# A change to a kernel

A Trainium2 kernel in raw Bass. Each change is traced through the code before it is run; then its result is given, and at the end why.

## The inputs

From the reference program:

~~~python
D_MODEL = 2048
BATCH = 1
SEQ = 256
DEPTH = 2
PLE_DIM = 256
N_BRANCH = 3
BRANCH_W = D_MODEL // 2
W_A = BRANCH_W
S5_GROUP = 16
S5_GROUPS = W_A // S5_GROUP
S5_STATE = 64
S5_DT_MIN = 0.001
S5_DT_MAX = 0.1
W_B = BRANCH_W
HY_ORDER = 2
HY_EMB = 33
HY_FF = 64
HY_DECAY_TARGET = 0.01
HY_FAST_DECAY = 0.3
HY_SLOW_DECAY = 1.5
MLA_HEADS = BRANCH_W // 128
MLA_NOPE = 128
MLA_ROPE = 64
MLA_V = 128
MLA_Q_LORA = D_MODEL // 4
MLA_KV_LORA = D_MODEL // 4
W_C = MLA_HEADS * MLA_V
ROPE_BASE = 10000.0
Q_BLOCK = 128
LN_EPS = 1e-5
RMS_EPS = 1e-6
DEEPNORM_ALPHA = (2 * DEPTH) ** 0.25
DEEPNORM_BETA = (8 * DEPTH) ** -0.25
SPLIT_SIZES = (W_A, W_A, 3 * W_B, W_B, MLA_Q_LORA, MLA_KV_LORA, MLA_ROPE, W_C,
               N_BRANCH * D_MODEL, D_MODEL)
N_IN = sum(SPLIT_SIZES)
kernel_name = "hybrid_s5_hyena_mla_deepnorm_encoder"
~~~

The reference program's inputs, by name, type and shape:

~~~text
x: float32 [1, 256, 2048]
p: float32 [2, 1, 256, 256]
positions: int32 [1, 256]
w_in: float32 [2, 2048, 16448]
s5_lambda_re: float32 [2, 2, 64, 64]
s5_lambda_im: float32 [2, 2, 64, 64]
s5_log_dt: float32 [2, 2, 64]
s5_b_re: float32 [2, 2, 64, 64, 16]
s5_b_im: float32 [2, 2, 64, 64, 16]
s5_c_re: float32 [2, 2, 64, 16, 64]
s5_c_im: float32 [2, 2, 64, 16, 64]
s5_d: float32 [2, 1024]
s5_w_glu: float32 [2, 1024, 1024]
s5_b_glu: float32 [2, 1024]
hy_conv_w: float32 [2, 3, 3072]
hy_conv_b: float32 [2, 3072]
hy_w1: float32 [2, 33, 64]
hy_b1: float32 [2, 64]
hy_w2: float32 [2, 64, 64]
hy_b2: float32 [2, 64]
hy_freq: float32 [2, 2, 64]
hy_w3: float32 [2, 64, 4096]
hy_b3: float32 [2, 4096]
hy_bias: float32 [2, 2, 1024]
mla_q_norm: float32 [2, 512]
mla_w_uq: float32 [2, 512, 1536]
mla_kv_norm: float32 [2, 512]
mla_w_ukv: float32 [2, 512, 2048]
w_lift: float32 [2, 3, 1024, 2048]
w_out: float32 [2, 2048, 2048]
w_ple: float32 [2, 256, 2048]
ln_g: float32 [2, 2048]
ln_b: float32 [2, 2048]
~~~

## The kernel

This version passes the check below. Parts that the changes do not touch are left out, as marked.

~~~python
import math
from contextlib import ExitStack
import numpy as np
import concourse.bass as bass
from concourse import mybir
F32 = mybir.dt.float32
F32R = mybir.dt.float32r
I32 = mybir.dt.int32
ALU = mybir.AluOpType
ACT = mybir.ActivationFunctionType
AX = mybir.AxisListType.X
P = 128
T = 256
D = 2048
DT = D // P
DEPTH = 2
W = 1024
WT = W // P
# ... lines 19 to 21 left out
DIRS = 2
PAIRS = 4
COLS = WT * DIRS * PAIRS
CHUNKS = 4
CW = 512
STEP = 4
HOPS = T // STEP
SEG = HOPS + 2
# ... lines 30 to 37 left out
SCALE = 192 ** -0.5
# ... lines 39 to 48 left out
B_AX = 0
B_S5 = B_AX + 8
# ... lines 51 to 61 left out
B_OUT = B_WPLE + 1
assert B_OUT + 16 == BLOCKS and all(b % 2 == 0 for b in (B_S5, B_LIFT0, B_LIFT, B_PLE, B_OUT0, B_OUT))
UNSPLIT = (11, 12, 14)
SPLITS = BLOCKS - UNSPLIT[2]
NEXT = BLOCKS
# ... lines 67 to 73 stand in the diff
    "hyc":  [4, 4, 6, 4, 18, 18, 18, 18],
    "lift": [4, 4, 4, 4, 0, 0, 0, 0],
    "ple":  [5, 5, 8, 8, 2, 2, 2, 2],
# ... lines 77 to 83 stand in the diff
def nth(layer, stage, bank, n):
    before = sum(FILLS[s][bank] for s in STAGES[:STAGES.index(stage)])
    return layer * PER_LAYER[bank] + (before + 1) + n
def read_out(layer, stage, bank, n):
    return nth(layer, stage, bank, n) + 1
def columns(*parts):
    at, out = 0, {}
# ... lines 91 to 94 left out
LP, LP_N = columns(("lam_re", COLS), ("lam_im", COLS), ("log_dt", COLS), ("d", WT), ("b_glu", WT),
                   ("conv_w0", 24), ("conv_w1", 24), ("conv_w2", 24), ("conv_b", 24), ("hy_bias", 16),
# ... lines 97 to 103 stand in the diff
    def did(self, ins):
        ins.then_inc(self.sem, 1)
        self.n += 1
    def wait(self, back=0):
        self.eng.wait_ge(self.sem, self.base + (self.n - back))
# ... lines 109 to 118 left out
def trunk(nc, x, blocks, lp, ln, bc, w1, w2, b3, decay, feats, pT, pos, angles, consts, out):
    with ExitStack() as ctx:
        def sb(name, cols, parts=P, dt=F32):
            return ctx.enter_context(nc.sbuf_tensor(name, [parts, cols], dt))
        def sem(name):
            return ctx.enter_context(nc.semaphore(name))
# ... lines 125 to 128 left out
        CON = sb("CON", CP_N)
        PAR = sb("PAR", LP_N)
        LNP = sb("LNP", 2 * DT)
        ANG = sb("ANG", 2)
# ... lines 133 to 139 stand in the diff
        def area(at, n):
            return ARENA[:, at * T:(at + n) * T]
# ... lines 142 to 145 left out
        def split(ap, n):
            return ap.rearrange("p (n w) -> p n w", n=n)
        def con(name):
            return CON[:, CP[name][0]:CP[name][1]]
# ... lines 150 to 158 left out
        ident, ones, half_pi, token4 = con("ident"), con("ones"), ANG[:, 1:2], con("token4")
# ... lines 160 to 164 left out
        U4 = area(73, 8)
# ... lines 166 to 176 stand in the diff
        LRAW, GRAW = area(65, 3)[:, 0:640], area(68, 3)[:, 0:640]
# ... lines 178 to 209 left out
        def tiles(buf, at, n, w=T):
            return buf[:, at:at + n * w].rearrange("p (n w) -> p n w", w=w)
        bank = [ctx.enter_context(nc.psum_tensor(f"bank{b}", [P, CW], F32)) for b in range(8)]
# ... lines 213 to 219 left out
        psum_free = [sem(f"psum_free{b}") for b in range(8)]
        x_loaded = [sem(f"x_loaded{i}") for i in range(GROUPS)]
        consts_loaded, pos_loaded, params_loaded, bc_loaded = sem("consts_loaded"), sem("pos_loaded"), sem("params_loaded"), sem("bc_loaded")
        setup_step, zeroed, b3_free = sem("setup_step"), sem("zeroed"), sem("b3_free")
        late_loaded = sem("late_loaded")
        b3_loaded, b3_cleared = sem("b3_loaded"), sem("b3_cleared")
        dec_loaded, dec_free = sem("dec_loaded"), sem("dec_free")
# ... lines 227 to 236 stand in the diff
        gelu_ready, z_ready, glu_done = sem("gelu_ready"), sem("z_ready"), sem("glu_done")
# ... lines 238 to 246 left out
        var_ready, res_ready = sem("var_ready"), sem("res_ready")
# ... lines 248 to 253 stand in the diff
                return layer * (BLOCKS // 2) + (BLOCKS // 2 + 1)
            return layer * (BLOCKS // 2) + (block_ // 2 + 1) + turn * (per // 2)
        def split_number(layer, block_, turn=0, per=0):
# ... lines 257 to 271 left out
        def make_wh(act, half, layer, *which):
            act.wait_ge(w_loaded[slot(which[0], half)], load_number(layer, *which) * 16)
            for q in (2 * half, 2 * half + 1):
                act.wait_ge(parts_used[q], split_number(layer, *which))
                nc.scalar.activation(wh[q], raw(which[0], q), ACT.Copy).then_inc(wh_ready[q], 1)
# ... lines 277 to 287 left out
        def _(sp):
            flat = blocks.rearrange("l b h p n -> (l b h) p n")
# ... lines 290 to 295 left out
            with sp.Fori(1, DEPTH * HALVES // RING) as turn:
                for s in range(RING):
                    sp.wait_ge(w_used[s], turn * 2)
                    sp.dma_start(slots[s], flat[turn * RING + s]).then_inc(w_loaded[s], 16)
            for s in range(2):
                sp.wait_ge(w_used[s], DEPTH * HALVES // RING * 2)
                sp.dma_start(slots[s], flat[s]).then_inc(w_loaded[s], 16)
            for i in range(GROUPS):
                for b in (2 * i, 2 * i + 1):
                    sp.wait_ge(psum_free[b], read_out(DEPTH - 1, "out", b, 1))
# ... lines 306 to 308 left out
        def _(pool):
# ... lines 310 to 312 left out
            pool.dma_start(PAR[:], lp[0]).then_inc(params_loaded, 16)
            pool.wait_ge(x_loaded[GROUPS - 1], 16)
            pool.dma_start(CON[:], consts).then_inc(consts_loaded, 16)
            pool.sem_inc(y4_free, 1)
            with pool.Fori(0, DEPTH) as layer:
                pool.wait_ge(xh_ready, layer * GROUPS + GROUPS)
# ... lines 319 to 342 stand in the diff
                pool.dma_start(FE[0:33, :], feats).then_inc(late_loaded, 16)
                for c in range(CHUNKS):
                    if c:
                        pool.wait_ge(psum_free[7], read_out(layer, "hyc", 7, hyc((c - 1) // 2, "taps", (c - 1) % 2, 7)))
                    else:
                        pool.wait_ge(b3_cleared, layer + 1)
                    pool.sem_inc(b3_free, 1)
                    for d in range(2):
                        pool.dma_start(B3[64 * d:64 * d + 1, :], b3[layer, c, d:d + 1, :]).then_inc(b3_loaded, 16)
                    if c == 0:
                        pool.wait_ge(psum_full[5], nth(layer, "mla", 5, 8))
                    elif c == 2:
                        pool.wait_ge(psum_free[7], read_out(layer, "hyc", 7, hyc(0, "inv", 1, 7)))
                    pool.sem_inc(dec_free, 1)
# ... lines 357 to 359 left out
                pool.dma_start(PAR[:], lp[layer + 1]).then_inc(params_loaded, 16)
                pool.dma_start(PTI, pT[layer]).then_inc(late_loaded, 16)
                pool.wait_ge(late_loaded, layer * 64 + 64)
        def round_phase(dve, st, src, k, r, last=None):
# ... lines 364 to 375 left out
        def _(dve):
# ... lines 377 to 425 left out
            with dve.Fori(0, DEPTH) as layer:
# ... lines 427 to 505 left out
                for r in range(2):
                    for d in range(2):
                        for raw_, tab, n in ((LRAW, LE, 4), (GRAW, GT, 5)):
                            src = raw_[:, r * 5 * COLS:(r * 5 + n) * COLS].rearrange("p (k c d q) -> p d c q k", k=n, d=2, q=PAIRS)[:, d]
                            dst = tab.rearrange("p (c r d q k) -> p r d c q k", r=2, d=2, q=PAIRS, k=n)[:, r, d]
                            if (d == 0) == (n == 4):
                                src = src[:, :, :, ::-1]
# ... lines 513 to 517 left out
                v.memset(rts[:, 0:PAIRS, 0:1], 0.0)
                st.did(v.memset(rts[:, PAIRS:8, HOPS - 1:HOPS], 0.0))
# ... lines 520 to 526 stand in the diff
                with dve.Fori(0, WT) as ct:
                    st.enter(ct, DVE_S5_STEPS)
# ... lines 529 to 532 left out
                    wl_for = lambda j, q: make_wl_quarter(q, layer, B_S5 + j + 1, ct, 8)
# ... lines 534 to 546 left out
                    wl_for(0, 0)
                    st.did(v.tensor_tensor(terms(half(T2, 0), 4), br, l_i, ALU.mult))
# ... lines 549 to 569 stand in the diff
                    st.did(v.tensor_scalar(half(T2, 1), half(T2, 0), MAGIC, -MAGIC, ALU.add, ALU.add))
                    wl_for(1, 1)
                    add_block(0)
                    st.wait()
                    v.tensor_tensor(half(CS, 1), half(T2, 1), half(T2, 0), ALU.subtract).then_inc(frac_ready, 1)
                    st.did(v.tensor_tensor(terms(T1, 5), cr, g_r, ALU.mult))
                    dve.wait_ge(frac_ready, layer * WT + (ct + 1))
                    wl_for(1, 2)
# ... lines 578 to 625 stand in the diff
                    st.wait()
                    for d in range(2):
                        way = slice(None) if d == 0 else slice(None, None, -1)
                        seg = slice(d * T, (d + 1) * T)
# ... lines 630 to 642 left out
                    v.tensor_tensor(state(0), by_seg(half(V, 0)), by_seg(half(T2, 1)), ALU.subtract).then_inc(s_ready, 1)
                    wl_for(6, 2)
                    v.tensor_tensor(state(1), by_seg(half(T2, 0)), by_seg(half(V, 1)), ALU.add).then_inc(s_ready, 1)
                    wl_for(6, 3)
                    dve.wait_ge(s_ready, layer * (2 * WT) + (ct * 2 + 2))
                    wl_for(7, 0)
                    add_block(6)
                    for q in range(1, 4):
                        wl_for(7, q)
# ... lines 652 to 658 stand in the diff
                    free(v.tensor_scalar(rs, bank[4 + i][:, 0:T], 1 / 512, 1e-6, ALU.mult, ALU.add), 4 + i)
# ... lines 660 to 674 left out
                def rotate(x1, x2, n, o1, o2, t1, t2):
# ... lines 676 to 678 left out
                    st.did(v.tensor_tensor(o1, t1, t2, ALU.subtract)); st.wait()
# ... lines 680 to 984 left out
        def _(act):
# ... lines 986 to 992 left out
            for i in range(GROUPS):
                act.wait_ge(x_loaded[i], 16)
                a.activation(group(XH, i), group(RES, i), ACT.Copy).then_inc(xh_ready, 1)
            with act.Fori(0, DEPTH) as layer:
                st = Steps(act, act_step, layer, ACT_STEPS)
                full = lambda b, s, n: act.wait_ge(psum_full[b], nth(layer, s, b, n))
                out_of = lambda b, s, n: act.wait_ge(psum_free[b], read_out(layer, s, b, n))
                free = lambda ins, b: ins.then_inc(psum_free[b], 1)
# ... lines 1001 to 1004 left out
                a.activation(S[9], S[5], ACT.Tanh, scale=0.5).then_inc(tanh_ready, 1)
                a.activation(S[10], S[6], ACT.Sin, scale=0.5).then_inc(tanh_ready, 1)
                a.activation(S[11], S[8], ACT.Sin, bias=half_pi, scale=-0.5).then_inc(tanh_ready, 1)
                for m in range(WT):
# ... lines 1009 to 1012 left out
                    by_step = UP[m].rearrange("p (t c) -> p t c", t=STEP)
# ... lines 1014 to 1037 stand in the diff
                    split_high(0)
                    evict(0)
# ... lines 1040 to 1049 stand in the diff
                    st.did(a.activation(cos_, sin_, ACT.Abs))
                    a.activation(sin_, sin_, ACT.Sin, scale=-2 * PI_LOW)
# ... lines 1052 to 1054 left out
                    rts = RT.rearrange("p (n c) -> p n c", c=HOPS)
                    rate = lambda at: R4[:, bass.ds(ct * 8 + at, PAIRS)].unsqueeze(2).to_broadcast([P, PAIRS, HOPS - 1])
# ... lines 1057 to 1083 stand in the diff
                a.activation(SQ, PROJ[:, 24 * T:32 * T], ACT.Square).then_inc(sq_ready, 1)
                act.wait_ge(s_ready, layer * (2 * WT) + 2 * WT)
                for ct in range(WT):
                    act.wait_ge(y_loaded, layer * (128 * WT) + 128 * (ct + 1))
                    a.activation(Ut[:, ct, :].rearrange("p (c t) -> p c t", t=STEP),
                                 U4[:, ct * T:(ct + 1) * T].rearrange("p (t c) -> p c t", t=STEP), ACT.Gelu_apprx_tanh).then_inc(gelu_ready, 1)
# ... lines 1090 to 1230 left out
        def _(pe):
# ... lines 1232 to 1236 left out
            with pe.Fori(0, DEPTH) as layer:
                def take_bank(b, stage, n):
                    pe.wait_ge(psum_free[b], nth(layer, stage, b, n))
                def out_of(b, stage, n):
                    pe.wait_ge(psum_free[b], read_out(layer, stage, b, n))
                def done(ins, b):
                    ins.then_inc(psum_full[b], 1)
                pending = []
                def release(ins):
                    if pending:
                        ins.then_inc(*pending.pop(0))
# ... lines 1248 to 1305 left out
                def gated_block(stage, g, p, x, y, *which):
                    b = 0 if p < 4 else 2
                    if p in (0, 4):
# ... lines 1309 to 1315 stand in the diff
                            pe.wait_ge(w_used[slot(which[0], half)], load_number(layer, *which) * 2 + (i // 4 - 1))
                            if which[0] == B_AX:
# ... lines 1318 to 1323 stand in the diff
                        if i == 3:
                            ins.then_inc(parts_used[q], 1)
                        elif i < 7:
# ... lines 1327 to 1335 stand in the diff
                settle()
# ... lines 1337 to 1420 stand in the diff
                    take_bank(4 + i, "mla", 0)
# ... lines 1422 to 1426 left out
                for k in range(WT):
                    w = unsplit(B_GLU + k // 2)
                    pe.wait_ge(gelu_ready, layer * WT + (k + 1))
                    for m in range(WT):
                        if k == 0 and m % 2 == 0:
                            take_bank(m // 2, "glu", 0)
                        at = (k % 2 * WT + m) * P
# ... lines 1434 to 1629 left out
                for g in range(GROUPS):
# ... lines 1631 to 1636 left out
                    for j in range(4) if g < 3 else range(3):
                        which = B_OUT + 4 * g + j if g or j else B_OUT0
                        for q in range(4):
                            part_made(q, which)
                            first = out_step(2 * g, 0, 4 * j + q, q)
# ... lines 1642 to 1660 left out
                for g in range(GROUPS):
                    for b in (2 * g, 2 * g + 1):
                        take_bank(b, "out", 1)
                    for m in range(4 * g, 4 * g + 4):
                        b = 2 * g + m // 2 % 2
                        for t in range(2):
                            at = (m % 2 * 2 + t) * P
# ... lines 1668 to 1670 left out
def block_of(tiles_):
    return np.concatenate(tiles_, axis=1)
def column_tiles(w, cols):
    return [w[k:k + P, cols] for k in range(0, w.shape[0], P)]
def weight_blocks(w_in, w_glu, w_uq, w_ukv, w3, w_lift, w_ple, w_out):
# ... lines 1676 to 1682 stand in the diff
    out += [block_of(column_tiles(w_in, np.tile(np.arange(32), 4) + c_kr + 32 * i)) for i in range(2)]
    out += [block_of(column_tiles(w_in, seg(z, m))) for z in (a_z, b_z, c_z) for m in range(WT)]
# ... lines 1685 to 1688 left out
    for half in range(2):
# ... lines 1690 to 1693 left out
    for half in range(2):
# ... lines 1695 to 1715 left out
def shape_constants():
    con = np.zeros((P, CP_N), np.float32)
    def put(name, a):
        con[:, CP[name][0]:CP[name][1]] = a
# ... lines 1720 to 1722 left out
    order = np.concatenate([np.arange(P), 255 - np.arange(P)])
# ... lines 1724 to 1727 left out
    put("isin", -np.sin(ang.T)[:P, by_parity] / T)
# ... lines 1729 to 1735 stand in the diff
    n_ch = 2 * W
# ... lines 1737 to 1744 left out
def kernel(x, p, positions, w_in, s5_lambda_re, s5_lambda_im, s5_log_dt, s5_b_re, s5_b_im, s5_c_re, s5_c_im,
# ... lines 1746 to 1760 left out
    con, angles, feats, decay = shape_constants()
# ... lines 1762 to 1772 left out
        ln.append(np.concatenate([feature_tiles(i[k][l]) for k in ("ln_g", "ln_b")], axis=1))
# ... lines 1774 to 1797 left out
~~~

## The check

Each version is built for the chip and then run in the instruction-level simulator with its race detector on. The run must end, and the outputs must be finite and agree with the reference within bounds. A version can fail by a data race, a semaphore race, a deadlock, NaN or inf, wrong values, a read of memory that it has not written, or a refusal by the build. The simulator fills memory that was never written with NaN and refuses most reads of bytes that still belong to an earlier tile.

## Change 1, to the kernel above

~~~diff
--- before.py
+++ after.py
@@ -67,7 +67,7 @@
 STAGES = ["ax", "s5", "glu", "mla", "lifta", "hyc", "lift", "ple", "out"]
 FILLS = {
     "ax":   [4, 4, 0, 0, 0, 0, 0, 0],
-    "s5":   [32, 32, 8, 8, 24, 16, 0, 8],
+    "s5":   [32, 32, 8, 8, 16, 8, 8, 8],
     "glu":  [1, 1, 1, 1, 0, 0, 0, 0],
     "mla":  [11, 11, 2, 2, 9, 9, 8, 8],
     "lifta": [4, 4, 4, 4, 0, 0, 0, 0],
@@ -77,7 +77,8 @@
     "out":  [2, 2, 2, 2, 2, 2, 2, 2],
 }
 ZIN = 24 + 2
-DVE_STEPS, DVE_S5_STEPS = 429, 22
+LAGS = 2 * STEP - 1
+DVE_STEPS, DVE_S5_STEPS = 421, 21
 SETUP_STEPS = 31
 ACT_STEPS, ACT_S5_STEPS = 8, 1
 PER_LAYER = [sum(FILLS[s][b] for s in STAGES) for b in range(8)]
@@ -97,7 +98,7 @@
                    ("q_norm", 4), ("kv_norm", 4),
                    ("b1", 1), ("b2", 1), ("freq0", 1), ("freq1", 1))
 CP, CP_N = columns(("cos", 2 * T), ("sin", 2 * T), ("icos", T), ("isin", T), ("token4", HOPS),
-                   ("ident", P), ("ones", P), ("eye4", 32))
+                   ("ident", P), ("ones", P), ("eye16", 16))
 class Steps:
     def __init__(self, eng, sem, layer, per_layer, first=0):
         self.eng, self.sem, self.base, self.n, self.per = eng, sem, layer * per_layer + first, 0, per_layer
@@ -133,7 +134,7 @@
         ROPE = sb("ROPE", 2 * T)
         NS = sb("NS", 16)[:]
         SM = sb("SM", 8)
-        sb("pad", 16)
+        sb("pad", 32)
         arena_at = nc.sbuf_base
         assert arena_at % 128 == 0, arena_at
         ARENA = nc.alloc_sbuf_tensor_at("ARENA", [P, 130 * T + T // 2], F32, offset=arena_at)
@@ -166,11 +167,12 @@
         T1, T2, V = area(65, 4), area(69, 4), area(81, 4)
         SP = area(85, 5)[:, 0:16 * SEG]
         TH, R4, RR = (area(85, 5)[:, 16 * SEG + i * COLS:16 * SEG + (i + 1) * COLS] for i in range(3))
-        E, ET, F, M = area(90, 8), area(98, 4), area(102, 10), area(112, 2)
+        E, EZ, ET, F, M = area(90, 4), area(94, 2), area(98, 4), area(102, 5), area(112, 1)
+        LAG = area(96, 1)[:, 0:LAGS * 16]
         CS, RT = area(116, 4), area(120, 2)
         LE, GT = area(122, 2), area(124, 3)[:, 0:COLS * 10]
         BK = ARENA[:, 126 * T + T // 2:130 * T + T // 2]
-        UC, DIAG = area(127, 1), area(85, 5)[:, 16 * SEG + 3 * COLS:16 * SEG + 3 * COLS + 32]
+        UC, DIAG = area(127, 1), area(85, 5)[:, 16 * SEG + 3 * COLS:16 * SEG + 3 * COLS + 16]
         Y4 = area(0, 1)
         UP = [(ET if m < 4 else BK)[:, m % 4 * T:(m % 4 + 1) * T] for m in range(WT)]
         SP0 = area(25, 3)
@@ -227,10 +229,12 @@
         dve_step, act_step = sem("dve_step"), sem("act_step")
         rope_arg, rope_ready = sem("rope_arg"), sem("rope_ready")
         half_angles, tanh_ready = sem("half_angles"), sem("tanh_ready")
-        us_written, us_landed, u4_loaded = sem("us_written"), sem("us_landed"), sem("u4_loaded")
+        us_written = [sem(f"us_written{i}") for i in range(2)]
+        us_landed, u4_loaded = sem("us_landed"), sem("u4_loaded")
         moved = sem("moved")
         e_ready, diag_ready = sem("e_ready"), sem("diag_ready")
-        uc_ready = sem("uc_ready")
+        uc_ready, ez_ready = sem("uc_ready"), sem("ez_ready")
+        lag_written, direct_done = sem("lag_written"), sem("direct_done")
         frac_ready, phase_ready = sem("frac_ready"), sem("phase_ready")
         f_ready, m_ready, s_ready = sem("f_ready"), sem("m_ready"), sem("s_ready")
         ys_written, y4_free, y_loaded = sem("ys_written"), sem("y4_free"), sem("y_loaded")
@@ -248,6 +252,7 @@
         stored = sem("stored")
         u_scratch = nc.dram_tensor("u_scratch", (DEPTH, WT, P, T), F32).ap()
         y_scratch = nc.dram_tensor("y_scratch", (WT, P, T), F32).ap()
+        lag_scratch = nc.dram_tensor("lag_scratch", (WT, P, LAGS * 16), F32).ap()
         block = ctx.enter_context(nc.Block())
         def load_number(layer, block_, turn=0, per=0):
             if block_ == NEXT:
@@ -319,24 +324,39 @@
                 pool.wait_ge(x_loaded[GROUPS - 1], 16)
                 pool.dma_start(LNP[:], ln[layer]).then_inc(bc_loaded, 16)
                 pool.dma_start(area(49, 16), bc[layer]).then_inc(bc_loaded, 16)
+                def load_input(m):
+                    pool.wait_ge(us_written[m % 2], layer * (8 * WT) + 16 * (m // 2 + 1))
+                    pool.sem_inc(us_landed, 1)
+                    by_step = u_scratch[layer, m].rearrange("(s n h) (t c) -> s t h n c", s=2, n=4, t=STEP)
+                    for s_ in range(2):
+                        for t in range(STEP):
+                            rows = slice(64 * s_ + 16 * t, 64 * s_ + 16 * t + 16)
+                            pool.dma_start(split(U4[rows, m * T:(m + 1) * T], 4), by_step[s_, t]).then_inc(u4_loaded, 16)
                 for m in range(WT):
                     pool.wait_ge(psum_free[m % 2], read_out(layer, "ax", m % 2, m // 2))
-                    pool.dma_start(u_scratch[layer, m], UP[m]).then_inc(us_written, 16)
-                    pool.wait_ge(us_written, layer * (16 * WT) + 16 * (m + 1))
-                    pool.sem_inc(us_landed, 1)
-                    by_step = u_scratch[layer, m].rearrange("(q g) (t c) -> t g q c", q=PAIRS, t=STEP)
-                    for t in range(STEP):
-                        pool.dma_start(split(U4[32 * t:32 * t + 32, m * T:(m + 1) * T], PAIRS), by_step[t]).then_inc(u4_loaded, 16)
+                    pool.dma_start(u_scratch[layer, m], UP[m]).then_inc(us_written[m % 2], 16)
+                    if m:
+                        load_input(m - 1)
+                load_input(WT - 1)
                 with pool.Fori(0, WT) as ct:
-                    pool.wait_ge(psum_free[7], read_out(layer, "s5", 7, ct))
+                    pool.wait_ge(psum_free[4], read_out(layer, "s5", 4, ct * 2 + 1))
+                    pool.dma_start(lag_scratch[ct], LAG).then_inc(lag_written, 16)
+                    pool.wait_ge(lag_written, layer * (16 * WT) + (ct * 16 + 16))
+                    by_half = lag_scratch[ct].rearrange("(s n h) x -> s h n x", s=2, n=4)
+                    for s_ in range(2):
+                        for t in range(STEP):
+                            rows = slice(64 * s_ + 16 * t, 64 * s_ + 16 * t + 16)
+                            pool.dma_start(split(M[rows, :], 4), by_half[s_][:, :, (STEP - 1 - t) * 16:(2 * STEP - 1 - t) * 16]).then_inc(m_ready, 16)
+                    for b in (6, 7):
+                        pool.wait_ge(psum_free[b], read_out(layer, "s5", b, ct))
                     pool.dma_start(y_scratch[ct], Y4).then_inc(ys_written, 16)
                     pool.wait_ge(ys_written, layer * (16 * WT) + (ct * 16 + 16))
                     pool.sem_inc(y4_free, 1)
-                    by_group = y_scratch[ct].rearrange("(g t h) (q c) -> q g h t c", g=2, t=STEP, q=PAIRS)
+                    by_group = y_scratch[ct].rearrange("(s t h) (q g c) -> q s g h t c", s=2, t=STEP, q=2, g=2)
                     for q in range(PAIRS):
                         for g_ in range(2):
                             rows = slice(32 * q + 16 * g_, 32 * q + 16 * g_ + 16)
-                            pool.dma_start(split(U4[rows, bass.ds(ct * T, T)], STEP), by_group[q, g_]).then_inc(y_loaded, 16)
+                            pool.dma_start(split(U4[rows, bass.ds(ct * T, T)], STEP), by_group[q // 2, q % 2, g_]).then_inc(y_loaded, 16)
                 pool.wait_ge(yl_ready, layer * 4 + 1)
                 pool.dma_start(W1[0:33, :], w1[layer]).then_inc(late_loaded, 16)
                 pool.dma_start(W2[0:64, :], w2[layer]).then_inc(late_loaded, 16)
@@ -520,7 +540,6 @@
                 st.wait()
                 add_input(6)
                 make_wl(dve, v, layer, B_AX + 8)
-                dve.wait_ge(zeroed, layer * 4 + 4)
                 dve.wait_ge(consts_loaded, 16)
                 dve.wait_ge(bc_loaded, layer * 32 + 32)
                 add_input(7)
@@ -549,21 +568,16 @@
                     wl_for(0, 1)
                     st.did(v.tensor_tensor(terms(half(T2, 1), 4), bi, l_r, ALU.mult))
                     wl_for(0, 2)
-                    rows = [slice(64 * g, 64 * g + 64) for g in range(2)]
-                    own = lambda buf, r, g: buf.rearrange("p (r n g h) -> p r n g h", r=2, g=2, h=16)[rows[g], r, :, g, :]
-                    flat = lambda buf, g: buf[rows[g], :].rearrange("p (n h) -> p n h", h=16)
-                    dve.wait_ge(psum_free[4], nth(layer, "s5", 4, ct * 3))
-                    v.tensor_tensor(DIAG, con("eye4"), PAR[:, bass.ds(ct + LP["d"][0], 1)].to_broadcast([P, 32]), ALU.mult).then_inc(diag_ready, 1)
+                    dve.wait_ge(psum_free[4], nth(layer, "s5", 4, ct * 2))
+                    v.tensor_tensor(DIAG, con("eye16"), PAR[:, bass.ds(ct + LP["d"][0], 1)].to_broadcast([P, 16]), ALU.mult).then_inc(diag_ready, 1)
                     st.wait(2)
-                    for g in range(2):
-                        v.tensor_tensor(own(E, 0, g), flat(half(T1, 0), g), flat(half(T1, 1), g), ALU.subtract).then_inc(e_ready, 1)
+                    v.tensor_tensor(half(E, 0), half(T1, 0), half(T1, 1), ALU.subtract).then_inc(e_ready, 1)
                     st.wait()
-                    for g in range(2):
-                        v.tensor_tensor(own(E, 1, g), flat(half(T2, 0), g), flat(half(T2, 1), g), ALU.add).then_inc(e_ready, 1)
+                    v.tensor_tensor(half(E, 1), half(T2, 0), half(T2, 1), ALU.add).then_inc(e_ready, 1)
                     wl_for(0, 3)
                     turns = TH[:, bass.ds(ct * 8, 8)].unsqueeze(2).to_broadcast([P, 8, HOPS])
                     hops = token4.unsqueeze(1).to_broadcast([P, 8, HOPS])
-                    dve.wait_ge(e_ready, layer * (4 * WT) + (ct * 4 + 4))
+                    dve.wait_ge(e_ready, layer * (2 * WT) + (ct * 2 + 2))
                     wl_for(1, 0)
                     st.did(v.tensor_tensor(half(T2, 0).rearrange("p (n c) -> p n c", n=8), turns, hops, ALU.mult))
                     st.wait()
@@ -578,48 +592,52 @@
                     st.did(v.tensor_tensor(terms(T2, 5), ci, g_i, ALU.mult))
                     wl_for(1, 3)
                     ft = [b[:, 0:40 * 16] for b in (T1, T2)]
-                    own_f = lambda r, g: F.rearrange("p (r n g c) -> p r n g c", r=2, g=2, c=80)[rows[g], r, :, g, :]
-                    flat_f = lambda buf, g: buf[rows[g], :].rearrange("p (n c) -> p n c", c=80)
-                    dve.wait_ge(psum_free[7], nth(layer, "s5", 7, ct))
-                    for g in range(2):
-                        st.wait(g)
-                        st.did(v.tensor_tensor(own_f(0, g), flat_f(ft[0], g), flat_f(ft[1], g), ALU.subtract))
-                        if g:
-                            st.wait()
-                        wl_for(2, g)
+                    for b in (6, 7):
+                        dve.wait_ge(psum_free[b], nth(layer, "s5", b, ct))
+                    st.wait()
+                    st.did(v.tensor_tensor(F[:, 0:40 * 16], ft[0], ft[1], ALU.subtract))
+                    wl_for(2, 0)
+                    st.wait()
+                    wl_for(2, 1)
                     st.did(v.tensor_tensor(terms(T1, 5), cr, g_i, ALU.mult))
                     wl_for(2, 2)
                     add_block(1)
                     st.did(v.tensor_tensor(terms(T2, 5), ci, g_r, ALU.mult))
                     wl_for(2, 3)
                     st.wait()
-                    for g in range(2):
-                        v.scalar_tensor_tensor(out=own_f(1, g), in0=flat_f(ft[0], g), scalar=-1.0, in1=flat_f(ft[1], g),
-                                               op0=ALU.mult, op1=ALU.subtract).then_inc(f_ready, 1)
-                        wl_for(3, g)
+                    v.scalar_tensor_tensor(out=F[:, 40 * 16:80 * 16], in0=ft[0], scalar=-1.0, in1=ft[1],
+                                           op0=ALU.mult, op1=ALU.subtract).then_inc(f_ready, 1)
+                    wl_for(3, 0)
+                    wl_for(3, 1)
                     wl_for(3, 2)
                     add_block(2)
                     wl_for(3, 3)
                     cos_, sin_ = half(CS, 0), half(CS, 1)
                     dve.wait_ge(phase_ready, layer * WT + (ct + 1))
-                    dve.wait_ge(f_ready, layer * (2 * WT) + (ct * 2 + 2))
+                    dve.wait_ge(f_ready, layer * WT + (ct + 1))
+                    of_class = lambda b, s_: b.rearrange("p (m s c) -> p s m c", s=2, c=HOPS)[:, s_].unsqueeze(1).to_broadcast([P, 2, 4, HOPS])
+                    by_part = lambda b: b.rearrange("p (r m c) -> p r m c", r=2, c=HOPS)
+                    def rotated(buf, wave, s_):
+                        return v.tensor_tensor(by_part(half(buf, s_)), of_class(wave, s_), by_part(bank[2 + s_][:, :]), ALU.mult)
                     full(2, "s5", ct)
-                    st.did(v.tensor_tensor(half(T1, 0), cos_, bank[2][:, :], ALU.mult))
+                    st.did(rotated(T1, cos_, 0))
                     wl_for(4, 0)
-                    free(v.tensor_tensor(half(T1, 1), sin_, bank[2][:, :], ALU.mult), 2)
+                    free(rotated(T2, sin_, 0), 2)
                     wl_for(4, 1)
                     add_block(3)
                     full(3, "s5", ct)
-                    st.did(v.tensor_tensor(half(T2, 0), cos_, bank[3][:, :], ALU.mult))
+                    st.did(rotated(T1, cos_, 1))
                     wl_for(4, 2)
-                    free(v.tensor_tensor(half(T2, 1), sin_, bank[3][:, :], ALU.mult), 3)
+                    free(rotated(T2, sin_, 1), 3)
                     wl_for(4, 3)
-                    out_of(3, "s5", ct)
+                    for b in (2, 3):
+                        out_of(b, "s5", ct)
+                    in_order = lambda b: b.rearrange("p (m s c) -> p s m c", s=2, c=HOPS)
+                    of_part = lambda b, r: b.rearrange("p (s r m c) -> p r s m c", s=2, r=2, c=HOPS)[:, r]
                     st.wait()
-                    st.did(v.tensor_tensor(half(V, 0), half(T1, 0), half(T2, 1), ALU.add))
+                    st.did(v.tensor_tensor(in_order(half(V, 0)), of_part(T1, 0), of_part(T2, 1), ALU.add))
                     wl_for(5, 0)
-                    out_of(2, "s5", ct)
-                    st.did(v.tensor_tensor(half(V, 1), half(T2, 0), half(T1, 1), ALU.subtract))
+                    st.did(v.tensor_tensor(in_order(half(V, 1)), of_part(T1, 1), of_part(T2, 0), ALU.subtract))
                     wl_for(5, 1)
                     add_block(4)
                     two = lambda b: b.rearrange("p (r c) -> p r c", r=2)
@@ -652,7 +670,8 @@
                     add_block(7)
                     st.wait()
                     st.leave(WT)
-                out_of(7, "s5", WT - 1)
+                for b in (6, 7):
+                    out_of(b, "s5", WT - 1)
                 for i in range(2):
                     rs = RS[:, i * T:(i + 1) * T]
                     full(4 + i, "mla", 0)
@@ -1014,24 +1033,21 @@
                     a.activation(by_step, bank[m % 2][:, T:2 * T].rearrange("p (c t) -> p t c", t=STEP), ACT.Copy).then_inc(moved, 1)
                     if m == 1:
                         act.wait_ge(consts_loaded, 16)
-                    if 1 <= m < 5:
-                        clear = (E[:, 0:4 * T], E[:, 4 * T:8 * T], F[:, 0:5 * T], F[:, 5 * T:10 * T])[m - 1]
-                        a.activation(clear, CON[:, 0:clear.shape[1]], ACT.Copy, scale=0.0).then_inc(zeroed, 1)
+                        a.activation(EZ, CON[:, 0:2 * T], ACT.Copy, scale=0.0).then_inc(zeroed, 1)
                 act.wait_ge(tanh_ready, layer * 3 + 3)
                 with act.Fori(0, WT) as ct:
                     st.enter(ct, ACT_S5_STEPS)
                     def evict(j):
                         full(j % 2, "s5", ct * 4 + j // 2)
                         a.activation(PROJ[:, bass.ds(ct * (8 * T) + j * T, T)], bank[j % 2][:, T:2 * T], ACT.Copy).then_inc(moved, 1)
-                    def turned(q):
-                        b = 4 + q % 2
-                        full(b, "s5", ct * (3, 2)[q % 2] + q // 2)
-                        free(a.activation(ET[:, q % 2 * CW:(q % 2 + 1) * CW], bank[b][:, :], ACT.Copy), b)
-                    def window(q, t):
-                        rows = slice(32 * t, 32 * t + 32)
-                        src = bank[4][32 * q:32 * q + 32, (3 - t) * 32:(7 - t) * 32]
-                        by_group = lambda b, order: b.rearrange(order, t=STEP, g=2)
-                        return a.activation(by_group(M[rows, q * P:(q + 1) * P], "p (g t h) -> p t g h"), by_group(src, "p (t g h) -> p t g h"), ACT.Copy)
+                    def turned(g):
+                        full(4 + g, "s5", ct * (2, 1)[g])
+                        free(a.activation(ET[:, g * CW:(g + 1) * CW], bank[4 + g][:, :], ACT.Copy), 4 + g)
+                    def first_step(g, d):
+                        rows, k = slice(64 * g, 64 * g + 64), (STEP - 1) * (1 - d)
+                        into = EZ[rows, :].rearrange("p (r d q g h) -> p r d q g h", r=2, d=2, q=PAIRS, g=2)[:, :, d, :, g, :]
+                        of = E[rows, :].rearrange("p (r d q k h) -> p r d q k h", r=2, d=2, q=PAIRS, k=STEP)[:, :, d, :, k, :]
+                        return a.activation(into, of, ACT.Copy)
                     def split_high(j):
                         for half in range(2):
                             make_wh(act, half, layer, B_S5 + j + 1, ct, 8)
@@ -1040,10 +1056,14 @@
                     split_high(1)
                     evict(1)
                     act.wait_ge(us_landed, layer * WT + WT)
-                    act.wait_ge(u4_loaded, layer * (64 * WT) + (ct * 64 + 64))
+                    act.wait_ge(u4_loaded, layer * (128 * WT) + (ct * 128 + 128))
                     a.activation(UC, U4[:, bass.ds(ct * T, T)], ACT.Copy).then_inc(uc_ready, 1)
                     turned(0)
                     turned(1)
+                    act.wait_ge(zeroed, layer + 1)
+                    for g in range(2):
+                        for d in range(2):
+                            first_step(g, d).then_inc(ez_ready, 1)
                     make_wh(act, 0, layer, B_S5 + 3, ct, 8)
                     act.wait_ge(frac_ready, layer * WT + (ct + 1))
                     cos_, sin_ = CS[:, 0:CW], CS[:, CW:2 * CW]
@@ -1057,27 +1077,23 @@
                     a.activation(rts[:, 0:PAIRS, 1:HOPS], rate(0), ACT.Copy)
                     a.activation(rts[:, PAIRS:8, 0:HOPS - 1], rate(PAIRS), ACT.Copy).then_inc(phase_ready, 1)
                     evict(2)
-                    turned(2)
-                    turned(3)
                     split_high(3)
                     evict(3)
+                    full(4, "s5", ct * 2 + 1)
+                    free(a.activation(LAG, bank[4][:, 0:LAGS * 16], ACT.Copy), 4)
                     split_high(4)
                     evict(4)
                     split_high(5)
                     evict(5)
-                    full(4, "s5", ct * 3 + 2)
-                    for q in range(PAIRS):
-                        for t in range(STEP):
-                            ins = window(q, t)
-                        if q < 2:
-                            make_wh(act, q, layer, B_S5 + 7, ct, 8)
-                    free(ins, 4)
+                    split_high(6)
                     evict(6)
                     split_high(7)
                     evict(7)
                     act.wait_ge(y4_free, layer * WT + (ct + 1))
-                    full(7, "s5", ct)
-                    free(a.activation(Y4, bank[7][:, 0:T], ACT.Copy), 7)
+                    for g in range(2):
+                        full(7 - g, "s5", ct)
+                        into = Y4.rearrange("p (q g c) -> p q g c", q=2, g=2)[:, :, g, :]
+                        free(a.activation(into, split(bank[7 - g][:, 0:P], 2), ACT.Copy), 7 - g)
                     st.leave(WT)
                 for b in (0, 1):
                     out_of(b, "s5", 31)
@@ -1309,7 +1325,7 @@
                         for t in range(2):
                             take_bank(b + t, stage, lifted(stage, b + t, g))
                     token_block(b, y if b else x, p - 4 if b else p, 2 if b else 4, *which)
-                def wide_half(b, half, *which):
+                def wide_half(b, half, *which, ahead=None):
                     for i in range(8):
                         q = half * 2 + i // 4
                         if i % 4 == 0:
@@ -1318,6 +1334,8 @@
                                 pe.wait_ge(xl_ready, layer * GROUPS + (q + 1))
                         h, l = (buf[q][:, i % 4 * P:(i % 4 + 1) * P] for buf in (wh, wl))
                         k = half * 8 + i
+                        if k == DT - 1 and ahead is not None:
+                            ahead()
                         ins = mm(bank[b][:, :], h, xx[:, :, k, :], start=(k == 0), stop=(k == DT - 1), skip_group_check=True)
                         release(ins)
                         ins = mm(bank[b][:, 0:T], l, xh[:, k, :], start=False, stop=(k == DT - 1), skip_group_check=True)
@@ -1327,9 +1345,9 @@
                             release(ins)
                     pending.append((parts_used[q], 1))
                     return ins
-                def wide_block(b, *which):
+                def wide_block(b, *which, ahead=None):
                     wide_half(b, 0, *which)
-                    done(wide_half(b, 1, *which), b)
+                    done(wide_half(b, 1, *which, ahead=ahead), b)
                 for m in range(WT):
                     take_bank(m % 2, "ax", m // 2)
                     wide_block(m % 2, B_AX + m)
@@ -1337,84 +1355,100 @@
                 pe.wait_ge(consts_loaded, 16)
                 with pe.Fori(0, WT) as ct:
                     part_of = lambda buf, r, d, q, w: buf[:, (r * 8 + d * PAIRS + q) * w:(r * 8 + d * PAIRS + q + 1) * w]
-                    uc = lambda q: UC[:, q * HOPS:(q + 1) * HOPS]
-                    def block_at(j):
+                    uc = lambda q, g: UC[:, (q // 2 * 2 + g) * HOPS:(q // 2 * 2 + g + 1) * HOPS]
+                    halves = [slice(64 * g, 64 * g + 64) for g in range(2)]
+                    def block_at(j, ahead=None):
                         take_bank(j % 2, "s5", ct * 4 + j // 2)
-                        wide_block(j % 2, B_S5 + j, ct, 8)
-                    def turn(q):
-                        b = 4 + q % 2
-                        if q == 0:
-                            pe.wait_ge(e_ready, layer * (4 * WT) + (ct * 4 + 4))
-                        take_bank(b, "s5", ct * (3, 2)[q % 2] + q // 2)
-                        for i in range(4):
-                            ins = nc.tensor.transpose(bank[b][:, i * P:(i + 1) * P], part_of(E, i % 2, i // 2, q, P), ident)
-                            if i < 3:
-                                release(ins)
-                        done(ins, b)
-                    def inputs(q):
-                        if q == 0:
-                            pe.wait_ge(uc_ready, layer * WT + (ct + 1))
-                            take_bank(2, "s5", ct)
-                            take_bank(3, "s5", ct)
-                        out_of(4 + q % 2, "s5", ct * (3, 2)[q % 2] + q // 2)
-                        for i in range(4):
-                            d, r = i // 2, i % 2
+                        wide_block(j % 2, B_S5 + j, ct, 8, ahead=ahead)
+                    def matrices_made():
+                        pe.wait_ge(e_ready, layer * (2 * WT) + (ct * 2 + 2))
+                        for g in range(2):
+                            take_bank(4 + g, "s5", ct * (2, 1)[g])
+                    def turn():
+                        for i in range(8):
                             for g in range(2):
-                                o = bank[2 + r][64 * g:64 * g + 64, (d * PAIRS + q) * HOPS:(d * PAIRS + q + 1) * HOPS]
-                                at = q % 2 * CW + i * P + 64 * g
-                                ins = mm(o, ET[:, at:at + 64], uc(q), start=True, stop=True)
-                                if q == PAIRS - 1 and d == g == 1:
-                                    done(ins, 2 + r)
+                                ins = nc.tensor.transpose(bank[4 + g][:, i * 64:(i + 1) * 64], E[halves[g], i * P:(i + 1) * P], ident[halves[g], halves[g]])
+                                if i == 7:
+                                    done(ins, 4 + g)
                                 else:
                                     release(ins)
+                    def matrices_turned():
+                        pe.wait_ge(uc_ready, layer * WT + (ct + 1))
+                        for b in (2, 3):
+                            take_bank(b, "s5", ct)
+                        for g in range(2):
+                            out_of(4 + g, "s5", ct * (2, 1)[g])
+                    def inputs():
+                        for i in range(8):
+                            for s_ in range(2):
+                                for g in range(2):
+                                    o = bank[2 + s_][halves[g], i * HOPS:(i + 1) * HOPS]
+                                    ins = mm(o, ET[halves[s_], g * CW + i * 64:g * CW + (i + 1) * 64], uc(i % 2 * 2 + s_, g)[halves[s_], :], start=True, stop=True)
+                                    if i == 7 and g == 1:
+                                        done(ins, 2 + s_)
+                                    else:
+                                        release(ins)
                     def lags():
-                        pe.wait_ge(f_ready, layer * (2 * WT) + (ct * 2 + 2))
-                        take_bank(4, "s5", ct * 3 + 2)
+                        pe.wait_ge(f_ready, layer * WT + (ct + 1))
+                        pe.wait_ge(ez_ready, layer * (4 * WT) + (ct * 4 + 4))
+                        take_bank(4, "s5", ct * 2 + 1)
+                        at_quarter = lambda q: slice(64 * (q % 2) + 32 * (q // 2), 64 * (q % 2) + 32 * (q // 2) + 32)
                         for d in range(2):
-                            at, first = (1 - d) * 96, (STEP - 1) * (1 - d) * 32
+                            at = (1 - d) * (STEP - 1) * 16
                             for r in range(2):
                                 for q in range(PAIRS):
-                                    w_ = part_of(E, r, d, q, P)[:, first:first + 32]
-                                    f = part_of(F, r, d, q, 160).rearrange("p (g k h) -> p k g h", g=2, h=16)[:, d:d + STEP]
-                                    release(mm(bank[4][32 * q:32 * q + 32, at:at + P], w_, f, start=(d == r == 0), stop=False, skip_group_check=True))
+                                    f = part_of(F, r, d, q, 80)[:, d * 16:d * 16 + 64]
+                                    release(mm(bank[4][at_quarter(q), at:at + 64], part_of(EZ, r, d, q, 32), f, start=(d == r == 0), stop=False, skip_group_check=True))
                         pe.wait_ge(diag_ready, layer * WT + (ct + 1))
+                        at = (STEP - 1) * 16
                         for q in range(PAIRS):
-                            ins = mm(bank[4][32 * q:32 * q + 32, 96:P], ident[:, 32 * q:32 * q + 32], DIAG, start=False, stop=True, skip_group_check=True)
+                            ins = mm(bank[4][at_quarter(q), at:at + 16], ident[:, 32 * q:32 * q + 32], DIAG, start=False, stop=True, skip_group_check=True)
                         done(ins, 4)
+                    def lags_spread():
+                        pe.wait_ge(m_ready, layer * (128 * WT) + (ct * 128 + 128))
+                        for b in (6, 7):
+                            take_bank(b, "s5", ct)
+                    def direct():
+                        for q in range(2):
+                            for g in range(2):
+                                for s_ in range(2):
+                                    at = slice((q * 2 + g) * 64, (q * 2 + g + 1) * 64)
+                                    ins = mm(bank[7 - g][halves[s_], q * HOPS:(q + 1) * HOPS], M[halves[s_], at], uc(q * 2, g)[halves[s_], :],
+                                             start=(q == 0), stop=False, skip_group_check=True)
+                                    if q == g == 1:
+                                        ins.then_inc(direct_done, 1)
+                                    else:
+                                        release(ins)
+                    def states_made():
+                        pe.wait_ge(s_ready, layer * (2 * WT) + (ct * 2 + 2))
+                        pe.wait_ge(direct_done, layer * (2 * WT) + (ct * 2 + 2))
                     def outputs():
-                        pe.wait_ge(s_ready, layer * (2 * WT) + (ct * 2 + 2))
-                        out_of(4, "s5", ct * 3 + 2)
-                        take_bank(7, "s5", ct)
-                        for q in range(PAIRS):
-                            o = [bank[7][64 * g:64 * g + 64, q * HOPS:(q + 1) * HOPS] for g in range(2)]
-                            for g in range(2):
-                                release(mm(o[g], M[:, q * P + 64 * g:q * P + 64 * g + 64], uc(q), start=True, stop=False))
+                        for q in range(2):
                             for d in range(2):
                                 for r in range(2):
-                                    f = lambda g: part_of(F, r, d, q, 160)[:, g * 80 + (1 - d) * 16:g * 80 + (1 - d) * 16 + 64]
-                                    x_ = part_of(SP, r, d, q, SEG)[:, 2 * d:2 * d + HOPS]
-                                    for g in range(2):
-                                        ins = mm(o[g], f(g), x_, start=False, stop=(d == 1 and r == 1))
-                        done(ins, 7)
+                                    for s_ in range(2):
+                                        for g in range(2):
+                                            f = part_of(F, r, d, 2 * q + s_, 80)[halves[g], (1 - d) * 16:(1 - d) * 16 + 64]
+                                            x_ = part_of(SP, r, d, 2 * q + s_, SEG)[halves[g], 2 * d:2 * d + HOPS]
+                                            ins = mm(bank[7 - g][halves[s_], q * HOPS:(q + 1) * HOPS], f, x_, start=False, stop=(d == 1 and r == 1), skip_group_check=True)
+                                            if q == d == r == s_ == 1:
+                                                done(ins, 7 - g)
+                                            else:
+                                                release(ins)
                     for b in (0, 1):
                         out_of(b, "ax", 3)
                     block_at(0)
-                    block_at(1)
-                    turn(0)
-                    turn(1)
-                    block_at(2)
-                    inputs(0)
-                    inputs(1)
-                    turn(2)
-                    turn(3)
+                    block_at(1, matrices_made)
+                    turn()
+                    block_at(2, matrices_turned)
+                    inputs()
                     block_at(3)
-                    inputs(2)
-                    inputs(3)
+                    lags()
                     block_at(4)
-                    lags()
                     block_at(5)
-                    block_at(6)
-                    block_at(7)
+                    block_at(6, lags_spread)
+                    direct()
+                    block_at(7, states_made)
                     outputs()
                 for i in range(2):
                     pe.wait_ge(sq_ready, layer + 1)
@@ -1676,7 +1710,8 @@
     seg = lambda at, m: slice(at + m * P, at + (m + 1) * P)
     a_x, a_z, b_u, b_z, c_q, c_kv, c_kr, c_z, gates, ple = np.cumsum(
         [0, W, W, 3 * W, W, 512, 512, 64, W, 3 * D])
-    out = [block_of(column_tiles(w_in, seg(a_x, m))) for m in range(WT)]
+    by_class = np.arange(P).reshape(2, 2, 32).transpose(1, 0, 2).reshape(-1)
+    out = [block_of(column_tiles(w_in, a_x + m * P + by_class)) for m in range(WT)]
     out += [block_of(column_tiles(w_in, seg(b_u, m))) for m in range(24)]
     out += [block_of(column_tiles(w_in, seg(c_q, m))) for m in range(4)]
     out += [block_of(column_tiles(w_in, seg(c_kv, m))) for m in range(4)]
@@ -1729,7 +1764,7 @@
     put("token4", STEP * np.arange(HOPS))
     put("ident", np.eye(P))
     put("ones", 1.0)
-    put("eye4", np.tile(np.eye(32), (PAIRS, 1)))
+    put("eye16", np.tile(np.eye(16), (2 * PAIRS, 1)))
     half = 32
     inv = np.float32(10000.0) ** (-np.arange(half, dtype=np.float32) / np.float32(half))
     angles = np.stack([np.tile(inv, 4), np.full(P, HALF_PI, np.float32)], axis=1).astype(np.float32)
~~~

### Trace

1. Hunks in order.
 - FILLS "s5": bank 4 24→16, bank 5 16→8, bank 6 0→8.
 - DVE_STEPS 429→421, DVE_S5_STEPS 22→21.
 - Constant eye4 (32) becomes eye16 (16); pad 16→32.
 - E 4 tiles, EZ new (94,2), F 5 tiles, M 1 tile, LAG at 96; DIAG 16 wide.
 - us_written becomes two semaphores; ez_ready, lag_written, direct_done and lag_scratch are new; m_ready is now counted by DMA.
 - Pool: input load one block behind, LAG spread through DRAM, new y rearrange.
 - DVE: zeroed wait gone, E/F without the own-group layout, new rotation.
 - ACT: EZ clear, first_step, LAG eviction, Y4 from banks 6 and 7.
 - PE: `ahead` waits; turn, inputs, direct and outputs use 64-row tiles.
 - Host: a_x columns permuted by by_class.

2. Fill counts over 8 trips. Bank 4 is filled by turn and lags, 2 × 8 = 16. Bank 5 is filled by turn, 8. Banks 2, 3, 6 and 7 get 8 each. ACT indices `ct * (2, 1)[g]` and `ct*2 + 1` match the PE's. Each fill has one free: turned, LAG, Y4 for `7 - g`, and the rotation for 2 and 3. The counts agree.

3. DVE steps. Old F part one had two did calls, the new one has one; rotation keeps two did plus two frees, and V keeps two did. That is one fewer per trip: 22→21, and 8 fewer per layer: 429→421. Closed.

4. Space. CON shrinks 16 columns and pad grows 16, both before arena_at, so the 128-byte assert is unchanged. SP 16·66 = 1056, plus 3·64, plus 16 = 1264 ≤ 1280. F needs 16·80 = 1280 = 5·256. EZ needs 16·32 = 512. LAG needs 7·16 = 112. No overlap among 90–94, 94–96, 96 and 98–102.

5. Input load. Can a us_written wait be met by another transfer? At m=2 the order is DMA 2 on semaphore 0, then `load_input(1)` on semaphore 1 ≥ 16; DMA 0 was waited for at m=1. Each semaphore has one in flight, 4·16 = 64 = 8·WT per layer. Closed. u4_loaded counts 8·16 = 128 per block, and ACT waits ct·128+128. Several blocks share it in flight on the Pool queue. The Trainium skill's DMA page warns that shared counts can be filled by a later transfer. The old lines counted all blocks on this one semaphore too, with 64 per block; the kind of wait is unchanged. It stays a small residue.

6. The permutation. by_class places original group pair q=2a+b at s=b, n=2a+g. by_step sends scratch row (s n h) to U4 row 64s+16t+h, column block n. `uc(q, g)` takes block `q // 2 * 2 + g`, rows halves[q%2]. They agree. On output, Y4 rows are (s t h), columns (q g c); `by_group[q // 2, q % 2, g_]` goes to rows 32q+16g, the original order that D and later weights use.

7. E, turn and inputs. E columns are (r d q k h), so 128-column block i holds q parity in its two 64-row halves after transposing; i%2 = q//2. `uc(i % 2 * 2 + s_, g)[halves[s_], :]` matches ET's halves[s_]. Operands start at partition 0 or 64, and lhsT and rhs share the rows. In turn, row tile g writes bank 4+g; in inputs, row tile s_ writes bank 2+s_. Two row tiles never share a bank there.

8. Rotation. Bank 2+s_ holds (r, m, c), with m=(d, q//2). of_class picks (m, s) from the wave, T1 = cos·x, T2 = sin·x. V0 = T1[r0]+T2[r1], V1 = T1[r1]−T2[r0], as before. The T2 products carry frees instead of did; `out_of(b, "s5", ct)` for both banks waits for them before V. Each instruction has at most one PSUM input.

9. E and EZ lifetimes. Does DVE overwrite E while ACT's first_step reads it? Before E of ct+1, DVE waits psum_free[4] at 2(ct+1), which needs the LAG eviction of ct; that follows lags, and lags waited for ez_ready. Ordered. first_step reads E after full(4), which follows e_ready. EZ is cleared at m=1 of each layer, with a wait on zeroed ≥ layer+1; ACT rewrites it only after the previous LAG eviction. E and F are now written whole, so dropping their clears and the DVE zeroed wait leaves no hole. Who uses tiles 94–95 at the end of a layer is in left-out lines.

10. F: `f_ready` counts only the second write, but DVE waited for the first through st.wait before issuing it, and PE waits ct+1. Overwriting F at ct+1 waits for psum_free of 6 and 7 at ct+1, after outputs. Closed.

11. LAG and M. Lag columns for d=0 are 48..112 and for d=1 are 0..64, so all 112 are written; first_mm comes once per quadrant in `start=(d == r == 0)`, and later columns find clear bits. Rows at_quarter are (s, q//2, g h) = (s n h), which by_half reads. M rows and all 256 columns are filled by 8 DMAs, 128 counts, and PE waits ct·128+128. The next trip's M DMAs follow the LAG eviction of ct+1, after direct of ct on the in-order PE. LAG's reuse is ordered through lag_written, m_ready and PE. Closed.

12. Deadlock. Block 1's last product waits for e_ready; both E writes precede wl_for(0,3), which block 1 needs anyway. Block 2 waits for turned(0) and turned(1); ACT reaches them after evict(1), and split_high(1)'s quarter 3 is released by the first transpose. lags waits f_ready, issued before wl_for(3,·). Block 6 waits m_ready: the LAG eviction follows evict(3) and only needs lags. split_high(6) needs the release by direct's first product, split_high(7) that of outputs. Pool takes LAG of ct before Y of ct, in production order. No cycle.

13. Direct and outputs. Direct sets first_mm at q=0 per bank and 64-partition half; q=1 overwrites on clear bits, then outputs accumulates. Row tile s_ writes halves[s_] of bank 7−g, so consecutive products from different row tiles use one bank but different quadrants. Is that a bank conflict? The PSUM page quotes AWS against different row tiles in one bank, while the measured error is for one bank × quadrant, and accesses in different quadrants measured clean for pairs of engines. The tiles here are (0,0) and (64,64), so no quadrant is shared. Outputs uses row tile g with bank 7−g, which does cross direct's quadrants, and `pe.wait_ge(direct_done, ...)` counts both last products, 2 per trip. Ordered.

14. Weighing. No printed line closes a fault. The riskiest new access is outputs adding onto direct's sums from another row tile, closed by the direct_done wait; direct's two row tiles in one bank remain the main doubt, and would be a bank conflict if judged per bank. A pass is the forecast.

Verdict before the run: it passes the check (chance of passing: 72 in 100).

### Result

The version passed the check. It also gave the right result on a Trainium2 chip.

## Why change 1 passed

A near version failed with a semaphore race:

~~~text
SemaphoreRace: Pool (I-177) waits for semaphore $158 us_written >= 16, which can be met by Pool (I-165) (incremented it to 16) and also by Pool (I-171) (incremented it to 32): on hardware the wait may pass after either.
~~~

From that version to this one (the hunks that bear on the fault; 11 others are left out):

~~~diff
--- before.py
+++ after.py
@@ -230,5 +230,6 @@
         rope_arg, rope_ready = sem("rope_arg"), sem("rope_ready")
         half_angles, tanh_ready = sem("half_angles"), sem("tanh_ready")
-        us_written, us_landed, u4_loaded = sem("us_written"), sem("us_landed"), sem("u4_loaded")
+        us_written = [sem(f"us_written{i}") for i in range(2)]
+        us_landed, u4_loaded = sem("us_landed"), sem("u4_loaded")
         moved = sem("moved")
         e_ready, diag_ready = sem("e_ready"), sem("diag_ready")
@@ -325,5 +326,5 @@
                 pool.dma_start(area(49, 16), bc[layer]).then_inc(bc_loaded, 16)
                 def load_input(m):
-                    pool.wait_ge(us_written, layer * (16 * WT) + 16 * (m + 1))
+                    pool.wait_ge(us_written[m % 2], layer * (8 * WT) + 16 * (m // 2 + 1))
                     pool.sem_inc(us_landed, 1)
                     by_step = u_scratch[layer, m].rearrange("(s n h) (t c) -> s t h n c", s=2, n=4, t=STEP)
@@ -334,5 +335,5 @@
                 for m in range(WT):
                     pool.wait_ge(psum_free[m % 2], read_out(layer, "ax", m % 2, m // 2))
-                    pool.dma_start(u_scratch[layer, m], UP[m]).then_inc(us_written, 16)
+                    pool.dma_start(u_scratch[layer, m], UP[m]).then_inc(us_written[m % 2], 16)
                     if m:
                         load_input(m - 1)
~~~

The place most open to failure is the delayed input load. `load_input(m - 1)` runs after the DMA of block m is issued, so two writes to `u_scratch` are in flight. In the near version both increment one `us_written`. The message names Pool I-177 waiting for 16, which I-165 (to 16) or I-171 (to 32) can meet: likely the DMAs of blocks 0 and 1. The wait could pass before block 0 has landed.

Here the wait and increment use `us_written[m % 2]`, with target `layer * (8 * WT) + 16 * (m // 2 + 1)`. At the wait for block 0 on semaphore 0, only block 1 is also in flight, on semaphore 1. Block 2, the next on semaphore 0, is issued after that wait. Each semaphore gets 4 × 16 = 64 per layer, equal to 8 × 8.

The message names the hazard, and the Trainium skill's DMA page gives the remedy: one semaphore per in-flight slot. The kernel before the change waited for each block before issuing the next, so one semaphore sufficed.

The 11 other hunks between the two versions are not printed here, and the message names only `us_written`.

The trace in hindsight. Step 5 decided it: it asked whether another transfer could meet the `us_written` wait and closed it by parity, the near version's exact fault. Step 9 left the later users of tiles 94–95 to unprinted lines. Step 13's doubt, two row tiles in one bank but separate quadrants, did not become an error in the simulator or on the chip. On step 5's residue: `u4_loaded` counts several blocks on one semaphore, and the Trainium skill's DMA page warns of DMAs in flight that share one; the simulator accepted it, and a right chip result alone does not prove every order safe.

To carry over. When a change delays a DMA's wait until after the next DMA is issued, check that each later increment of the same semaphore that the wait does not count is ordered after that wait, or after the increments that the wait counts; where it is ordered after neither, the wait may be met by either DMA, and one cure is to give the two DMAs different semaphores.
